# A change to a kernel

A Trainium2 kernel in raw Bass. Each change is traced through the code before it is run; then its result is given, and at the end why.

## The inputs

From the reference program:

~~~python
D_MODEL = 1024
BATCH = 1
SEQ = 256
DEPTH = 2
CHUNK = 64
N_A_LAYERS = DEPTH // 2
N_B_LAYERS = DEPTH - N_A_LAYERS
M_HEADS = 4
M_QK_DIM = D_MODEL // (2 * M_HEADS)
M_V_DIM = D_MODEL // M_HEADS
M_QK_WIDTH = M_HEADS * M_QK_DIM
M_V_WIDTH = M_HEADS * M_V_DIM
M_IN_WIDTH = 2 * M_QK_WIDTH + 2 * M_V_WIDTH + 2 * M_HEADS
GATE_SOFTCAP = 15.0
MH_NORM_EPS = 1e-6
A_HEADS = 16
A_KV_HEADS = 4
A_HEAD_DIM = D_MODEL // A_HEADS
A_GROUP = A_HEADS // A_KV_HEADS
A_KV_WIDTH = A_KV_HEADS * A_HEAD_DIM
WINDOW = 128
WINDOW_CHUNKS = WINDOW // CHUNK
ROPE_THETA = 10000.0
N_EXPERTS = 16
N_GROUPS = 4
EXPERTS_PER_GROUP = N_EXPERTS // N_GROUPS
TOP_K = 2
D_FF_EXPERT = D_MODEL // 2
DN_ALPHA = (2.0 * DEPTH) ** 0.25
DN_BETA = (8.0 * DEPTH) ** -0.25
LN_EPS = 1e-5
kernel_name = 'yoco_mlstm_swa_sink_grouped_moe_deepnorm'
~~~

The reference program's inputs, by name, type and shape:

~~~text
x: float32 [1, 256, 1024]
w_in_a: float32 [1, 1024, 3080]
b_gates_a: float32 [1, 8]
mh_norm_a: float32 [1, 1024]
w_out_a: float32 [1, 1024, 1024]
w_kv_shared: float32 [1024, 512]
w_q_b: float32 [1, 1024, 1024]
sinks_b: float32 [1, 16]
w_out_b: float32 [1, 1024, 1024]
w_router: float32 [1024, 16]
b_router: float32 [16]
w_gu: float32 [2, 16, 1024, 1024]
w_down: float32 [2, 16, 512, 1024]
ln_g: float32 [2, 2, 1024]
ln_b: float32 [2, 2, 1024]
~~~

## The kernel

This version passes the check below. Parts that the changes do not touch are left out, as marked.

~~~python
import concourse.bass as bass
from concourse import mybir
from contextlib import ExitStack
F32 = mybir.dt.float32
I32 = mybir.dt.int32
BF16 = mybir.dt.bfloat16
ACT = mybir.ActivationFunctionType
ALU = mybir.AluOpType
AX_X = mybir.AxisListType.X
SEQ, D = 256, 1024
P = 128
NT = SEQ // P
KC = D // P
HALF = 512
M_HEADS, M_V = 4, 256
M_QK = 128
QK_W, V_W = M_HEADS * M_QK, M_HEADS * M_V
A_HEADS, A_KV, DH, CHUNK = 16, 4, 64, 64
PAIRS = A_HEADS // 2
KV_W = A_KV * DH
EXPERTS, GROUPS, FF = 16, 4, 512
# ... lines 22 to 24 left out
BLOCK = 32
GW = 32 + M_HEADS
START = 2
ROUND_OPS = 6
QUADS = EXPERTS // 4
# ... lines 30 to 32 left out
TOP = 2
LN_EPS, MH_EPS = 1e-5, 1e-6
LOW = -1.0e30
TAKEN = 2.0e30
RING = 22
U_QK, U_V, U_O, U_WO = 0, 4, 8, 12
U_MOE = [16, 122]
U_KV, U_Q, U_WOB = 112, 114, 118
# ... lines 41 to 44 left out
def build(nc, x, w_in_a, b_gates_a, mh_norm_a, w_out_a, w_kv_shared, w_q_b, sinks_b, w_out_b,
          w_router, b_router, w_gu, w_down, ln_g, ln_b, rope, out):
    ctx = ExitStack()
    with ctx:
        def sb(name, shape, dt=F32):
            return ctx.enter_context(nc.sbuf_tensor(name, shape, dt))
        def sem(name):
            return ctx.enter_context(nc.semaphore(name))
        ring = [sb(f"ring{n}", [P, 2, D]) for n in range(RING)]
        ident = sb("ident", [P, P])
        tri = sb("tri", [P, P])
        misc = sb("misc", [P, 8])
        ones, token_no, b_gate, extra_f = misc[:, 0:1], misc[:, 1:2], misc[0:GW, 2:3], misc[:, 4:8]
        rank16 = sb("rank16", [P, EXPERTS])
        rank4 = rank16[:, EXPERTS - GROUPS:EXPERTS]
# ... lines 60 to 63 left out
        hT = sb("hT", [P, KC, SEQ])
        bufA = sb("bufA", [P, 2048])
        bufB = sb("bufB", [P, 2048])
        bufC = sb("bufC", [P, 1536])
        v_shift = sb("v_shift", [P, NT, KV_W])
        w_rt = sb("w_rt", [P, KC, EXPERTS])
        b_rt = sb("b_rt", [P, EXPERTS])
        sink = sb("sink", [P, A_HEADS // 2])
        cs = sb("cs", [P, NT, DH])
        st = sb("st", [P, 160])
# ... lines 74 to 92 left out
        pick = [bufC[:, n * 256:(n + 1) * 256].rearrange("p (t e s) -> p t e s", t=NT, e=4) for n in range(2)]
# ... lines 94 to 102 left out
        r_logit = bufC[:, 1376:1408]
        r_prob = bufC[:, 1408:1440].rearrange("p (t e) -> p t e", t=NT)
        r_sums = bufC[:, 1440:1472].rearrange("p (n e) -> p n e", n=2)
        w_norm = [v_shift[:, 1, 128:256].rearrange("p (k e) -> p k e", k=KC), w_rt]
        norm_col = sb("norm_col", [P, 2, 2, KC])
        w_sum = sb("w_sum", [P, 2, 2, EXPERTS])
        r_sel = st[:, 64:96].rearrange("p (t e) -> p t e", t=NT)
        r_a = st[:, 96:128].rearrange("p (t e) -> p t e", t=NT)
        r_s = st[:, 128:160]
        ro = bufC[:, 1280:1376].rearrange("p (a n) -> p a n", a=3)
        r_low = ro[:, 0, :].rearrange("p (t e) -> p t e", t=NT)
        r_cut = ro[:, 1, :].rearrange("p (t e) -> p t e", t=NT)
        oh = ro[:, 2, :].rearrange("p (t e) -> p t e", t=NT)
        top8 = sb("top8", [P, NT, 8])
        seek = sb("seek", [P, NT, 8])
        pos = sb("pos", [P, EXPERTS, NT])
        lane_no = sb("lane_no", [P, P])
        block_no = sb("block_no", [P, EXPERTS])
        gate = sb("gate", [P, EXPERTS, NT])
        extra = sb("extra", [P, 2], I32)
        ln = st[:, 0:40].rearrange("p (t n) -> p t n", t=NT)
# ... lines 124 to 130 stand in the diff
        freed = sem("freed")
        x_in = [[sem(f"x_in{j}{t}") for t in range(NT)] for j in range(2)]
        gates_w_in, params_in = sem("gates_w_in"), sem("params_in")
# ... lines 134 to 141 stand in the diff
        gates_done, gates_read = sem("gates_done"), sem("gates_read")
        v_done, v_sb = sem("v_done"), sem("v_sb")
# ... lines 144 to 151 left out
        mix_done = sem("mix_done")
        ln_rows, ln_std_in, ln_std, ln_ready = sem("ln_rows"), sem("ln_std_in"), sem("ln_std"), sem("ln_ready")
# ... lines 154 to 159 stand in the diff
        heT_sb, back_sb = sem("heT_sb"), sem("back_sb")
        mh_used, num_sb, std_ready, rms_in, rms_std, gated = (
# ... lines 162 to 165 left out
        ov = [{n: sem(f"ov{l}_{n}") for n in ("w_in", "w_used", "pick", "x", "xs", "gu", "silu", "he", "t",
# ... lines 167 to 174 left out
        dch, ach = sem("dch"), sem("ach")
        stored = sem("stored")
        block = ctx.enter_context(nc.Block())
        def slot(i):
            return ring[i % RING], ring_in[i % RING]
# ... lines 180 to 186 stand in the diff
        def _(sp):
            def free_slot(i):
# ... lines 189 to 272 left out
        def _(pool):
# ... lines 274 to 306 left out
            for hd in range(M_HEADS):
                pool.wait_ge(w_exp, hd + 1)
                for blk in range(2):
                    d = wts[:, hd, 256 * blk:256 * blk + P]
                    nc.gpsimd.tensor_tensor(d, d, tri[:, :], ALU.mult).then_inc(w_masked, 1)
# ... lines 312 to 318 left out
        def _(pe):
            mm = nc.tensor.matmul
# ... lines 321 to 330 left out
            def stay_awake(bank, n):
                for _ in range(n):
                    mm(pb[bank][:, :], ident[:, :], ident[:, 0:1].to_broadcast([P, HALF]), start=True, stop=True)
            def turn_sum(l, t, j):
                pe.wait_ge(summed, 4 * l + 2 * t + j + 1)
# ... lines 336 to 346 stand in the diff
                    turn(h, n, t, j, bank0)
            def wait_hT(n, t):
                pe.wait_ge(hT_act, 3 * n + t + 2)
                if t:
                    pe.wait_ge(hT_dve, n + 1)
            def project(i0, t, c, bank, done, between={}, frees=False):
                for k in range(KC):
                    if k in between:
                        between[k]()
                    if t == 0 and c == 0 and k % 2 == 0:
                        need(i0 + k // 2)
                    last = mm(pb[bank][:, :], hT[:, k, t * P:(t + 1) * P],
                              slot(i0 + k // 2)[0][:, k % 2, c * HALF:(c + 1) * HALF], start=k == 0, stop=k == KC - 1)
                    if frees and k == 0:
                        last.then_inc(freed, 1)
                    if t == 1 and c == 1 and k in (1, 3, 5):
                        last.then_inc(freed, 1)
                last.then_inc(done, 1)
# ... lines 365 to 367 left out
            def ln_bcast(l, which, g0, b0):
                r = 2 * l + which
                for c in range(2):
                    bcast_row(g0 + c, r, c)
# ... lines 372 to 387 stand in the diff
            for j in range(2):
                for t in range(NT):
                    pe.wait_ge(x_in[j][t], 16)
                    turn(h, 0, t, j, 4)
            for k in range(KC):
                if k % 2 == 0:
                    need(U_QK + k // 2)
                if k % 4 == 0:
                    pe.wait_ge(hT_act, 1 + k // 2)
                    pe.wait_ge(hT_dve, 1)
# ... lines 398 to 463 left out
            for c in range(2):
                project(U_WO, 0, c, c, mix_done, frees=c == 0)
            pe.wait_ge(gated, 2)
            for j in range(2):
# ... lines 468 to 511 stand in the diff
                            last = nc.tensor.transpose(to, rows_of(h, t, k), table)
                        else:
                            last = mm(to, rows_of(h, t, k), table, start=True, stop=True)
                    last.then_inc(x_got, 1)
                def gate_up(u):
                    m, g = u // 4, u % 4
                    pe.wait_ge(he_ready, E0 + u)
                    for k in range(KC):
# ... lines 520 to 522 left out
                            need(u_gu(l, u) + k // 2)
                        if g == 0 and k % 4 == 0:
# ... lines 525 to 532 stand in the diff
                                      slot(u_gu(l, u) + k // 2)[0][:, k % 2, :]
                                      .rearrange("p (a c n) -> p c a n", a=2, c=2)[:, c],
                                      start=k == 0, stop=k == KC - 1)
                        if k % 2:
                            last.then_inc(freed, 1)
                def turn_table(m):
                    pe.wait_ge(pickg_ready, Q0 + (m + 1))
                    if m < QUADS - 1:
                        pe.wait_ge(x_sb, x_before(l, m + 1) + 4)
# ... lines 542 to 545 left out
                def down(u):
                    pe.wait_ge(heT_sb, E0 + (u + 1))
                    for t in range(NT):
                        pe.wait_ge(y_sb[t], (E0 + u) * 2 - START)
# ... lines 550 to 564 left out
                def scatter(m):
                    pe.wait_ge(back_sb, Q0 + (m + 1))
                    for t in range(NT):
                        pe.wait_ge(y_sb[t], (E0 + 4 * m) * 2 + (8 - START))
                        for c in range(2):
                            ins = mm(pb[4 + 2 * t + c][:, :], back[:, t * P:(t + 1) * P],
                                     ye[t][:, c * HALF:(c + 1) * HALF], start=False, stop=m == QUADS - 1,
# ... lines 572 to 580 stand in the diff
                    u, more = 4 * m, m + 1 < QUADS
# ... lines 582 to 694 left out
            def score(t):
                pe.wait_ge(qT_sb, 4 * t + 4)
                for (tt, par, jj) in SC_ORDER:
# ... lines 698 to 700 left out
                    for gg in range(2):
                        for ci in range(2):
                            g, c = 2 * jj + gg, 2 * t + ci
                            lo = max(0, c - 1) * CHUNK
                            hi = (c + 1) * CHUNK
# ... lines 706 to 746 left out
            project(U_WOB, 0, 0, 0, mix_done, {4: second_scores})
            project(U_WOB, 0, 1, 1, mix_done, {2: lambda: turn_probs(4), 4: lambda: attend(4),
                                            6: lambda: turn_probs(6)})
# ... lines 750 to 757 stand in the diff
            A = nc.scalar.activation
            n_ach = [0]
            def link(ins):
                n_ach[0] += 1
                ins.then_inc(ach, 1)
                act.wait_ge(ach, n_ach[0])
            for first in (x_sb, silu_done):
                act.sem_inc(first, START)
# ... lines 766 to 774 left out
            def take_hT(n, t, bank0):
                for j in range(t, 2):
                    act.wait_ge(turned, 4 * n + 2 * t + j + 1)
                    A(hT[:, 4 * j:4 * j + 4, t * P:(t + 1) * P],
                      pb[bank0 + 2 * t + j][:, :].rearrange("p (k n) -> p k n", k=4), ACT.Copy).then_inc(hT_act, 1)
            def ln_std_part(n, t):
                act.wait_ge(ln_std_in, NT * n + t + 1)
                A(ln[:, t, 15:16], ln[:, t, 14:15], ACT.Sqrt).then_inc(ln_std, 1)
# ... lines 783 to 802 left out
            for g in range(8):
                act.wait_ge(freed, U_V)
                A(qkT[:, g, :], pb[g // 2][:, (g % 2) * SEQ:(g % 2 + 1) * SEQ], ACT.Copy,
                  scale=1.0 if g < 4 else float(M_QK) ** -0.5).then_inc(qk_sb, 1)
# ... lines 807 to 813 left out
            for n, bank in enumerate((5, 6, 7, 4)):
                act.wait_ge(v_done, n + 1)
                A(val[:, n // 2, (n % 2) * HALF:(n % 2 + 1) * HALF], pb[bank][:, :], ACT.Copy).then_inc(v_sb, 1)
            act.wait_ge(d2a, 2)
            A(st[:, 8:16], st[:, 8:16], ACT.Exp).then_inc(a2d, 1)
            for hd in range(M_HEADS):
                act.wait_ge(w_arg, 2 * hd + 2)
                A(wts[:, hd, :], wts[:, hd, :], ACT.Exp).then_inc(w_exp, 1)
            def o_gate(n, bank):
                act.wait_ge(o_done, n + 1)
                A(gate_o[:, n // 2, (n % 2) * HALF:(n % 2 + 1) * HALF], pb[bank][:, :], ACT.Sigmoid).then_inc(o_sb, 1)
# ... lines 825 to 828 left out
            for hd in range(M_HEADS):
                act.wait_ge(num_done, hd + 1)
                for t in range(NT):
                    c = t * M_HEADS + hd
                    A(wts[:, hd, t * P:t * P + M_V], pb[hd][:, t * M_V:(t + 1) * M_V], ACT.Square,
                      scale=st[:, 16 + c:17 + c], accum_out=st[:, 24 + c:25 + c]).then_inc(sq_done, 1)
                    act.wait_ge(sq_done, hd * 2 + t + 1)
            act.wait_ge(rms_in, 1)
            A(st[:, 32:40], st[:, 32:40], ACT.Sqrt).then_inc(rms_std, 1)
            act.wait_ge(std_ready, 1)
            for t in range(NT):
                for hd in range(M_HEADS):
                    c = 40 + t * M_HEADS + hd
                    A(val[:, t, hd * M_V:(hd + 1) * M_V], pb[hd][:, t * M_V:(t + 1) * M_V], ACT.Copy,
                      scale=st[:, c:c + 1]).then_inc(num_sb, 1)
            o_gate(2, 5)
# ... lines 845 to 864 stand in the diff
                    g = u % 4
                    act.wait_ge(freed, u_dn(l, u) + 2)
                    for t in range(NT):
                        A(ye[t][g * BLOCK:(g + 1) * BLOCK, HALF:2 * HALF],
                          pb[2][64 + t * BLOCK:64 + (t + 1) * BLOCK, :], ACT.Copy).then_inc(y_sb[t], 1)
# ... lines 870 to 877 stand in the diff
                        A(ln_row[n][:, c * HALF:(c + 1) * HALF], pb[bank][:, :], ACT.Copy).then_inc(rows_sb, 1)
# ... lines 879 to 881 left out
                for m in range(QUADS):
# ... lines 883 to 924 left out
            for t in range(NT):
# ... lines 926 to 929 left out
                A(v_shift[64:128, t, :], pb[4 + t][0:64, KV_W:2 * KV_W], ACT.Copy).then_inc(v_split, 1)
            for b in range(2):
                act.wait_ge(kT_done, b + 1)
                A(kT[:, 2 * b:2 * b + 2, :].rearrange("p g n -> p (g n)"), pb[4 + b][:, :], ACT.Copy).then_inc(kT_sb, 1)
# ... lines 934 to 940 left out
            def exps(n):
# ... lines 942 to 947 left out
                for s in range(4):
                    A(prob[n % 2][:, s * P:(s + 1) * P], pb[b][:, s * P:(s + 1) * P], ACT.Exp,
                      bias=st[:, o + 4 + s:o + 5 + s], scale=float(DH) ** -0.5, accum_out=st[:, o + 12 + s:o + 13 + s]
                      ).then_inc(e_done, 1)
                A(st[:, o + 8:o + 12], st[:, o + 8:o + 12], ACT.Exp).then_inc(e_done, 1)
            take_qT(0)
            for n in range(4):
                exps(n)
# ... lines 956 to 965 stand in the diff
            V = nc.vector
            n_dch = [0]
            def link(ins):
                n_dch[0] += 1
                ins.then_inc(dch, 1)
                dve.wait_ge(dch, n_dch[0])
            def take_hT(n, t, bank0):
                if t == 0:
                    return
                dve.wait_ge(turned, 4 * n + 2 * t + 1)
                V.tensor_copy(hT[:, 0:4, t * P:(t + 1) * P], pb[bank0 + 2 * t][:, :].rearrange("p (k n) -> p k n", k=4)
                              ).then_inc(hT_dve, 1)
# ... lines 978 to 980 left out
            def fold_norm(l):
# ... lines 982 to 987 left out
                V.tensor_reduce(w_sum[:, l, 0, :], by_k(w), AX_X, ALU.add).then_inc(router_ready, 1)
            def ln_half(n, t, c, src, bank0):
                dve.wait_ge(mix_done, 4 * n + 2 * t + c + 1)
                cc = slice(c * HALF, (c + 1) * HALF)
                V.scalar_tensor_tensor(out=src[:, t, cc], in0=h[:, t, cc], scalar=ALPHA,
                                       in1=pb[bank0 + 2 * t + c][:, :], op0=ALU.mult, op1=ALU.add).then_inc(summed, 1)
                dve.wait_ge(summed, 2 * n + 2 * t + c + 1)
                link(V.bn_stats(ln[:, t, 6 * c:6 * c + 6], src[:, t, cc]))
            def ln_apply(t, c, src, b_banks):
# ... lines 997 to 1009 stand in the diff
            def ln_tile(n, t, src, g_banks, b_banks, turns=0, whole=True):
                link(V.bn_aggr(ln[:, t, 12:14], ln[:, t, 0:12]))
                V.tensor_scalar(ln[:, t, 14:15], ln[:, t, 13:14], LN_EPS, None, ALU.add).then_inc(ln_std_in, 1)
# ... lines 1013 to 1024 left out
            for first in (pick_ready, pickg_ready, he_ready, heT_sb, back_sb, y_sb[0], y_sb[1]):
                dve.sem_inc(first, START)
            V.memset(seek[:, :, :], LOW)
            dve.wait_ge(turned, 2)
            V.tensor_copy(hT[:, 0:4, P:2 * P], pb[6][:, :].rearrange("p (k n) -> p k n", k=4)).then_inc(hT_dve, 1)
# ... lines 1030 to 1037 left out
            V.tensor_tensor(lane[5], lane[1], lane[2], ALU.subtract).then_inc(lanes_ready, 1)
# ... lines 1039 to 1044 left out
            for hd in range(M_HEADS):
                mb = pb[5 + hd // 2][:, (hd % 2) * SEQ:(hd % 2 + 1) * SEQ]
                V.tensor_scalar(wts[:, hd, 0:SEQ], mb, st[:, hd:hd + 1], 0.0, ALU.add, ALU.min).then_inc(w_arg, 1)
# ... lines 1048 to 1054 left out
            dve.wait_ge(cols_in, 16 * 4)
# ... lines 1056 to 1062 left out
            V.reciprocal(st[:, 16:24], st[:, 40:48]).then_inc(den_inv, 1)
            dve.wait_ge(sq_done, 8)
            V.tensor_scalar(st[:, 32:40], st[:, 24:32], 1.0 / M_V, MH_EPS, ALU.mult, ALU.add).then_inc(rms_in, 1)
            dve.wait_ge(rms_std, 1)
            link(V.reciprocal(st[:, 40:48], st[:, 32:40]))
            V.tensor_tensor(st[:, 40:48], st[:, 40:48], st[:, 16:24], ALU.mult).then_inc(std_ready, 1)
            dve.wait_ge(mh_bcast, 1)
            for t in range(NT):
                for c, bank in ((0, 7), (1, 4)):
# ... lines 1072 to 1074 left out
                    link(V.tensor_tensor(gate_o[:, t, cc], gate_o[:, t, cc], pb[bank][:, :], ALU.mult))
                    ins = V.tensor_tensor(val[:, t, cc], val[:, t, cc], gate_o[:, t, cc], ALU.mult)
# ... lines 1077 to 1139 stand in the diff
                link(V.tensor_tensor(r_sel, oh, r_prob, ALU.mult))
                link(V.reduce_sum(r_s[:, 0:2], r_sel, AX_X))
# ... lines 1142 to 1148 stand in the diff
                link(V.tensor_scalar(extra_f[:, 1:2], extra_f[:, 0:1], float(BLOCK), None, ALU.is_gt))
                for r in range(2, P // BLOCK):
                    link(V.tensor_scalar(extra_f[:, 2:3], extra_f[:, 0:1], float(r * BLOCK), None, ALU.is_gt))
                    link(V.tensor_tensor(extra_f[:, 1:2], extra_f[:, 1:2], extra_f[:, 2:3], ALU.add))
                V.tensor_copy(extra[:, l:l + 1], extra_f[:, 1:2]).then_inc(lists, 1)
# ... lines 1154 to 1156 left out
            def make_dest():
# ... lines 1158 to 1169 left out
                for g in range(1, GROUPS):
                    link(V.scalar_tensor_tensor(out=d_step, in0=d_free, scalar=float(g * BLOCK), in1=total[:, :, :, g],
                                                op0=ALU.is_ge, op1=ALU.mult))
                    link(V.tensor_tensor(d_free, d_free, d_step, ALU.add))
                link(V.tensor_reduce(d_sum, by_expert(st[:, 96:128]), AX_X, ALU.add))
                link(V.scalar_tensor_tensor(out=d_step, in0=d_sum, scalar=1.0, in1=d_free, op0=ALU.subtract, op1=ALU.mult))
                link(V.tensor_tensor(dest[:, :, :], d_in, d_step, ALU.subtract))
            def make_perm(m):
# ... lines 1178 to 1187 stand in the diff
                for c in range(2):
                    for t in range(NT):
                        for jh in range(2):
                            q_in, q_out = 32 * (2 * c + t), 32 * (2 * c + jh)
                            last = V.transpose(heT[to][q_out:q_out + 32, :].rearrange("p (k s) -> p k s", k=FC)[:, :, t * BLOCK:(t + 1) * BLOCK],
                                               act_g[n][q_in:q_in + 32, jh * P:(jh + 1) * P].rearrange("p (a k) -> p k a", k=FC))
                return last
            def experts(l):
                Q0, E0 = QUADS * l + START, EXPERTS * l + START
# ... lines 1197 to 1199 left out
                def take_table(m):
                    dve.wait_ge(table_done, QUADS * l + m + 1)
                    V.tensor_copy(back, pb[3][:, 0:2 * P]).then_inc(back_sb, 1)
                def turn_inner(u):
                    dve.wait_ge(he_ready, E0 + (u + 1))
                    turn_blocks(u % 2, u == EXPERTS - 1).then_inc(heT_sb, 1)
                def take_y(u):
                    g = u % 4
                    dve.wait_ge(freed, u_dn(l, u) + 2)
# ... lines 1209 to 1221 stand in the diff
                make_dest()
                dve.wait_ge(lists, l + 1)
# ... lines 1224 to 1226 left out
                for m in range(QUADS):
                    u, more = 4 * m, m + 1 < QUADS
                    if m == 0:
                        dve.wait_ge(pick_ready, Q0 + 1)
                    make_pickg(m).then_inc(pickg_ready, 1)
                    if more:
                        make_perm(m + 1).then_inc(pick_ready, 1)
# ... lines 1234 to 1276 left out
            def overflow(l, rounds):
                s = ov[l]
                with dve.If(rounds > 0):
                    dve.wait_ge(mix_done, 4 * (2 * l + 1) + 4)
                    with dve.Fori(0, rounds) as j:
                        done = j * (EXPERTS + ROUND_OPS)
                        V.tensor_scalar(pos[:, :, :], pos[:, :, :], float(BLOCK), None, ALU.subtract).then_inc(s["dve"], 1)
# ... lines 1284 to 1289 left out
                        V.tensor_scalar(near[:, :, :], near[:, :, :], 1.0, 1.0e6, ALU.subtract, ALU.mult).then_inc(s["dve"], 1)
                        dve.wait_ge(s["dve"], done + 4)
                        V.tensor_tensor(near[:, :, :], near[:, :, :], pos[:, :, :], ALU.add).then_inc(s["dve"], 1)
                        dve.wait_ge(s["dve"], done + 5)
                        V.tensor_scalar(near[:, :, 1], near[:, :, 1], float(BLOCK), None, ALU.add).then_inc(s["dve"], 1)
                        with dve.Fori(0, EXPERTS) as e:
# ... lines 1296 to 1299 left out
                            make_pickg1(e).then_inc(s["pick"], 1)
# ... lines 1301 to 1306 left out
                            dve.wait_ge(s["w_used"], n * (KC + FC) + (KC + FC + START))
                            V.tensor_copy(ye1[0:64, 0:HALF], pb[2][0:64, :])
                            V.tensor_copy(ye1[0:64, HALF:2 * HALF], pb[2][64:128, :]).then_inc(s["ys"], 1)
                    dve.wait_ge(s["z"], rounds * EXPERTS + START)
# ... lines 1311 to 1317 stand in the diff
                for t in range(NT):
                    moe_norm(2 * l + 1, t)
            moe(0)
            for t in range(NT):
                take_hT(3, t, 4)
# ... lines 1323 to 1411 left out
~~~

## The check

Each version is built for the chip and then run in the instruction-level simulator with its race detector on. The run must end, and the outputs must be finite and agree with the reference within bounds. A version can fail by a data race, a semaphore race, a deadlock, NaN or inf, wrong values, a read of memory that it has not written, or a refusal by the build. The simulator fills memory that was never written with NaN and refuses most reads of bytes that still belong to an earlier tile.

## Change 1, to the kernel above

~~~diff
--- before.py
+++ after.py
@@ -124,7 +124,9 @@
         count = st[:, 0:64]
         d_free, d_sum, d_step, d_in = [st[:, 64 + 8 * n:72 + 8 * n].rearrange("p (m t) -> p m t", t=NT) for n in range(4)]
         d_old = st[:, 128:160]
+        raw = [bufC[:, 1472 + 32 * n:1504 + 32 * n] for n in range(NT)]
         near = st[:, 64:96].rearrange("p (e t) -> p e t", t=NT)
+        warm = sb("warm", [P, 8])
         dest = sb("dest", [P, QUADS, NT])
         pb = [ctx.enter_context(nc.psum_tensor(f"pb{n}", [P, HALF], F32)) for n in range(8)]
         ring_in = [sem(f"ring_in{n}") for n in range(RING)]
@@ -134,8 +136,8 @@
         rows_in, rows_part, rows_ready = sem("rows_in"), sem("rows_part"), sem("rows_ready")
         gate_zero = sem("gate_zero")
         consts, counted = sem("consts"), sem("counted")
-        cols_in, router_ready, summed, x_dve, sums_done = (
-            sem("cols_in"), sem("router_ready"), sem("summed"), sem("x_dve"), sem("sums_done"))
+        cols_in, router_ready, summed, x_dve = (
+            sem("cols_in"), sem("router_ready"), sem("summed"), sem("x_dve"))
         turned = sem("turned")
         hT_dve, hT_act = sem("hT_dve"), sem("hT_act")
         qk_sb = sem("qk_sb")
@@ -154,6 +156,7 @@
         logits, rt_exp_in, rt_exp, chosen, placed, lists = (
             sem("logits"), sem("rt_exp_in"), sem("rt_exp"), sem("chosen"), sem("placed"), sem("lists"))
         pick_ready, pickg_ready = sem("pick_ready"), sem("pickg_ready")
+        pick_early = sem("pick_early")
         x_got, x_sb = sem("x_got"), sem("x_sb")
         table_done = sem("table_done")
         silu_done, he_ready = sem("silu_done"), sem("he_ready")
@@ -180,7 +183,7 @@
         def landed(i):
             return 16 * (i // RING + 1)
         def x_before(l, m):
-            return START + 14 * l + (4 * m - 2 if m else 0)
+            return START + 15 * l + (4 * m - 1 if m else 0)
         SCB = [[[0, 1], [4, 5]], [[2, 3], [6, 7]]]
         SC_ORDER = [(t, par, jj) for t in range(NT) for jj in range(2) for par in range(2)]
         @block.sync
@@ -336,11 +339,15 @@
                 turn(h, 2 + 2 * l, t, j, 0)
             def route_rows(l, t, ks):
                 for k in ks:
-                    last = mm(pb[0][:, t * EXPERTS:(t + 1) * EXPERTS], hT[:, k, t * P:(t + 1) * P], w_norm[l][:, k, :],
+                    last = mm(pb[1 + t][:, 0:EXPERTS], hT[:, k, t * P:(t + 1) * P], w_norm[l][:, k, :],
                               start=k == 0, stop=k == KC - 1)
-                    if t == 0 and k == 0:
+                    if t and k == 0:
                         last.then_inc(freed, 1)
                 return last
+            def place(l, t):
+                pe.wait_ge(chosen, 2 * l + t + 1)
+                mm(pb[1 + t][:, 16:32], tri[:, :], oh[:, t, :], start=True, stop=True)
+                mm(pb[1 + t][:, 32:48], ones[:, 0:1].to_broadcast([P, P]), oh[:, t, :], start=True, stop=True).then_inc(placed, 1)
             def turn_h(n, ln_no, t, bank0):
                 for j in range(2):
                     pe.wait_ge(ln_ready, 2 * (NT * ln_no + t) + j + 1)
@@ -372,16 +379,16 @@
                     last = bcast_row(b0 + c, 4 + r, c)
                 last.then_inc(ln_rows, 1)
             def before_moe(l):
-                def first_tile():
+                def first_turns():
                     for j in range(2):
                         turn_sum(l, 0, j)
-                def sums():
-                    turn_sum(l, 1, 0)
+                def first_rows():
                     pe.wait_ge(router_ready, l + 1)
                     wait_hT(2 + 2 * l, 0)
-                    mm(pb[0][:, 32:64], ones[:, 0:1].to_broadcast([P, P]), w_sum[:, l, :, :].rearrange("p n e -> p (n e)"),
-                       start=True, stop=True).then_inc(sums_done, 1)
-                return {1: first_tile, 6: sums}
+                    mm(pb[1][:, 64:96], ones[:, 0:1].to_broadcast([P, P]), w_sum[:, l, :, :].rearrange("p n e -> p (n e)"),
+                       start=True, stop=True)
+                    route_rows(l, 0, range(KC)).then_inc(logits, 1)
+                return {2: first_turns, 5: first_rows}, {5: lambda: place(l, 0), 7: lambda: turn_sum(l, 1, 0)}
             for first in (x_got, ov[0]["w_used"], ov[1]["w_used"], ov[0]["z"], ov[1]["z"]):
                 pe.sem_inc(first, START)
             pe.wait_ge(consts, NCONST)
@@ -468,44 +475,27 @@
                 turn(val, 1, 1, j, 0)
             ln_bcast(0, 0, 4, 6)
             wait_hT(1, 1)
-            project(U_WO, 1, 0, 2, mix_done)
-            project(U_WO, 1, 1, 3, mix_done, before_moe(0))
+            early, late = before_moe(0)
+            project(U_WO, 1, 0, 2, mix_done, early)
+            project(U_WO, 1, 1, 3, mix_done, late)
             def moe(l):
-                pe.wait_ge(hT_dve, 3 + 2 * l)
-                route_rows(l, 0, range(0, 4))
-                turn_sum(l, 1, 1)
-                route_rows(l, 0, range(4, KC))
-                route_rows(l, 1, range(0, 4))
-                wait_hT(2 + 2 * l, 1)
-                route_rows(l, 1, range(4, KC)).then_inc(logits, 1)
                 def seed(t, c):
                     pe.wait_ge(ln_ready, 2 * (2 * NT * l + t) + c + 1)
                     mm(pb[4 + 2 * t + c][:, :], alpha_i[:, :], h[:, t, c * HALF:(c + 1) * HALF],
                        start=True, stop=False, skip_group_check=True)
-                stay_awake(1, 2)
-                pe.wait_ge(ln_ready, 2 * (2 * NT * l + 1) + 1)
-                for c in range(2):
-                    seed(0, c)
-                stay_awake(1, 2)
-                pe.wait_ge(chosen, l + 1)
-                for t in range(NT):
-                    mm(pb[1][:, t * 16:(t + 1) * 16], tri[:, :], oh[:, t, :], start=True, stop=True)
-                mm(pb[1][:, 32:64], ones[:, 0:1].to_broadcast([P, P]), ro[:, 2, :], start=True, stop=True).then_inc(placed, 1)
-                pe.wait_ge(ln_ready, 2 * (2 * NT * l + 1) + 2)
-                seed(1, 0)
                 Q0, E0 = QUADS * l + START, EXPERTS * l + START
                 def gather(m, f, bank):
                     half, t = f // 2, f % 2
-                    if f == 0:
+                    if m == 0 and f == 0:
+                        pe.wait_ge(pick_early, l + 1)
+                    elif f == (0 if m else 1):
                         pe.wait_ge(pick_ready, Q0 + (m + 1))
                     if m and f == 1:
                         pe.wait_ge(back_sb, Q0 + m - 1)
                     if m:
                         pe.wait_ge(x_sb, x_before(l, m) + 2 * half)
-                    elif f == 2:
+                    elif f == 3:
                         pe.wait_ge(counted, l + 1)
-                    elif f == 3:
-                        pe.wait_ge(x_sb, x_before(l, 0) + 1)
                     for k in range(4 * half, 4 * half + 4):
                         to, table = pb[bank][:, (k % 4) * P:(k % 4 + 1) * P], pick[m % 2][:, t, :, :].rearrange("p e s -> p (e s)")
                         if m:
@@ -525,8 +515,9 @@
                             if m:
                                 pe.wait_ge(x_sb, x_before(l, m) + 2 * (k // 4 + 1))
                             else:
-                                pe.wait_ge(x_sb, x_before(l, 0) + (k // 4 + 1))
-                                pe.wait_ge(x_dve, 2 * l + (k // 4 + 1))
+                                pe.wait_ge(x_sb, x_before(l, 0) + 3)
+                                if k:
+                                    pe.wait_ge(x_dve, l + 1)
                         for c in range(2):
                             last = mm(pb[0][c * 64:(c + 1) * 64, :].rearrange("p (a n) -> p a n", a=2),
                                       xe[m % 2][:, k, g * SLOTS:(g + 1) * SLOTS],
@@ -572,9 +563,23 @@
                                      skip_group_check=True)
                             if m == QUADS - 1:
                                 ins.then_inc(mix_done, 1)
+                gather(0, 0, 0)
+                turn_sum(l, 1, 1)
+                gather(0, 2, 1)
+                pe.wait_ge(hT_dve, 3 + 2 * l)
+                route_rows(l, 1, range(0, 4))
+                wait_hT(2 + 2 * l, 1)
+                route_rows(l, 1, range(4, KC)).then_inc(logits, 1)
+                stay_awake(3, 2)
+                pe.wait_ge(ln_ready, 2 * (2 * NT * l + 1) + 1)
+                for c in range(2):
+                    seed(0, c)
                 stay_awake(3, 1)
-                for f, bank in enumerate((3, 2, 1, 3)):
-                    gather(0, f, bank)
+                place(l, 1)
+                pe.wait_ge(ln_ready, 2 * (2 * NT * l + 1) + 2)
+                seed(1, 0)
+                gather(0, 1, 3)
+                gather(0, 3, 2)
                 gate_up(0)
                 seed(1, 1)
                 for m in range(QUADS):
@@ -750,8 +755,9 @@
             attend(6)
             ln_bcast(1, 0, 4, 6)
             pe.wait_ge(outT_sb, 4)
-            project(U_WOB, 1, 0, 2, mix_done)
-            project(U_WOB, 1, 1, 3, mix_done, before_moe(1))
+            early, late = before_moe(1)
+            project(U_WOB, 1, 0, 2, mix_done, early)
+            project(U_WOB, 1, 1, 3, mix_done, late)
             moe(1)
         @block.scalar
         def _(act):
@@ -845,20 +851,15 @@
             take_hT(1, 0, 0)
             o_gate(3, 6)
             take_hT(1, 1, 0)
-            take_hT(2, 0, 0)
-            ln_std_part(0, 0)
-            take_hT(2, 1, 0)
-            ln_std_part(0, 1)
             def moe(l):
-                A(extra_f[:, 3:4], ones[:, 0:1], ACT.Exp)
-                act.wait_ge(rt_exp_in, l + 1)
-                for t in range(NT):
-                    A(r_prob[:, t, :], r_logit[:, t * EXPERTS:(t + 1) * EXPERTS], ACT.Exp, bias=r_s[:, t:t + 1], scale=-1.0,
-                      accum_out=r_s[:, 2 + t:3 + t]).then_inc(rt_exp, 1)
+                def exps_of(t):
+                    act.wait_ge(rt_exp_in, 2 * l + t + 1)
+                    A(r_prob[:, t, :], r_logit[:, 0:EXPERTS], ACT.Exp, bias=r_s[:, 0:1], scale=-1.0,
+                      accum_out=r_s[:, 2:3]).then_inc(rt_exp, 1)
                 Q0, E0 = QUADS * l + START, EXPERTS * l + START
                 def take_x(m, f, bank=1):
                     half, t = f // 2, f % 2
-                    act.wait_ge(x_got, (Q0 + m) * 4 + f + 1 - 3 * START)
+                    act.wait_ge(x_got, (Q0 + m) * 4 + (f if m else (0, 2, 1)[f]) + 1 - 3 * START)
                     A(xe[m % 2][:, 4 * half:4 * half + 4, :].rearrange("p k (e t s) -> p k e t s", e=4, t=NT)[:, :, :, t, :],
                       pb[bank][:, :].rearrange("p (k e s) -> p k e s", k=4, e=4), ACT.Copy).then_inc(x_sb, 1)
                 def take_y(u):
@@ -870,8 +871,18 @@
                 def silu(u):
                     act.wait_ge(freed, u_gu(l, u) + 4)
                     A(act_g[u % 2], pb[0][:, 0:256], ACT.Silu).then_inc(silu_done, 1)
-                take_x(0, 0, 3)
+                take_hT(2 + 2 * l, 0, 0)
+                ln_std_part(2 * l, 0)
+                A(warm[:, 0:1], ones[:, 0:1], ACT.Exp)
+                exps_of(0)
+                A(warm[:, 1:2], ones[:, 0:1], ACT.Sqrt)
+                take_x(0, 0, 0)
+                take_hT(2 + 2 * l, 1, 0)
+                ln_std_part(2 * l, 1)
+                A(warm[:, 2:3], ones[:, 0:1], ACT.Exp)
                 take_x(0, 2, 1)
+                exps_of(1)
+                take_x(0, 1, 3)
                 def take_row(n):
                     act.wait_ge(rows_done, 2 * l + n + 1)
                     for c, bank in ((0, 1), (1, 3)):
@@ -956,10 +967,6 @@
             take_qT(1)
             for n in range(4, 8):
                 exps(n)
-            take_hT(4, 0, 0)
-            ln_std_part(2, 0)
-            take_hT(4, 1, 0)
-            ln_std_part(2, 1)
             moe(1)
         @block.vector
         def _(dve):
@@ -997,13 +1004,69 @@
                 cc = slice(c * HALF, (c + 1) * HALF)
                 V.scalar_tensor_tensor(out=h[:, t, cc], in0=src[:, t, cc], scalar=ln[:, t, 16:17],
                                        in1=pb[b_banks[c]][:, :], op0=ALU.mult, op1=ALU.add).then_inc(ln_ready, 1)
+            def route(l, t):
+                mean, rstd, shift = ln[:, t, 12:13], ln[:, t, 16:17], r_cut[:, t, :]
+                nl, hi = r_logit[:, 0:EXPERTS], r_logit[:, 0:8].rearrange("p (q a) -> p q a", a=2)
+                link(V.tensor_scalar(shift, r_sums[:, 0, :], mean, rstd, ALU.mult, ALU.mult))
+                V.tensor_scalar(ln[:, t, 17:18], rstd, -1.0, None, ALU.mult)
+                link(V.tensor_tensor(shift, shift, r_sums[:, 1, :], ALU.subtract))
+                dve.wait_ge(logits, 2 * l + t + 1)
+                link(V.scalar_tensor_tensor(out=nl, in0=pb[1 + t][:, 0:EXPERTS], scalar=ln[:, t, 17:18], in1=shift,
+                                            op0=ALU.mult, op1=ALU.add))
+                V.tensor_reduce(r_s[:, 0:1], nl, AX_X, ALU.min).then_inc(rt_exp_in, 1)
+                if t:
+                    ln_apply(1, 0, h, (6, 7))
+                dve.wait_ge(rt_exp, 2 * l + t + 1)
+                link(V.reciprocal(r_s[:, 4:5], r_s[:, 2:3]))
+                link(V.scalar_tensor_tensor(out=r_sel[:, t, :], in0=r_prob[:, t, :], scalar=r_s[:, 4:5], in1=b_rt[:, :],
+                                            op0=ALU.mult, op1=ALU.add))
+                s4 = r_sel[:, t, :].rearrange("p (q a b) -> p q a b", a=2, b=2)
+                sums = r_s[:, 8:20].rearrange("p (q a) -> p q a", a=3)
+                V.tensor_tensor(sums[:, :, 0:2], s4[:, :, :, 0], s4[:, :, :, 1], ALU.add)
+                link(V.tensor_tensor(hi, s4[:, :, :, 0], s4[:, :, :, 1], ALU.max))
+                link(V.tensor_tensor(sums[:, :, 2], hi[:, :, 0], hi[:, :, 1], ALU.add))
+                gs, key = r_logit[:, 16:20], r_logit[:, 24:28]
+                link(V.reduce_max(gs.rearrange("p (q o) -> p q o", o=1), sums, AX_X))
+                link(V.reduce_max(r_s[:, 0:1], gs, AX_X))
+                link(V.scalar_tensor_tensor(out=key, in0=gs, scalar=r_s[:, 0:1], in1=rank4, op0=ALU.is_equal, op1=ALU.mult))
+                link(V.reduce_max(r_s[:, 2:3], key, AX_X))
+                pen, inside = r_s[:, 8:12], r_s[:, 20:24]
+                V.tensor_scalar(inside, key, r_s[:, 2:3], None, ALU.is_equal)
+                link(V.tensor_scalar(pen, key, r_s[:, 2:3], 1.0, ALU.is_equal, ALU.subtract))
+                q4 = lambda ap: ap.rearrange("p (q a) -> p q a", a=4)
+                b4 = lambda ap: ap.rearrange("p (q o) -> p q o", o=1).to_broadcast([P, 4, 4])
+                link(V.scalar_tensor_tensor(out=q4(r_low[:, t, :]), in0=b4(pen), scalar=-LOW, in1=q4(r_sel[:, t, :]),
+                                            op0=ALU.mult, op1=ALU.add))
+                link(V.max(top8[:, t, :], r_low[:, t, :]))
+                link(V.tensor_copy(seek[:, t, 0:TOP], top8[:, t, 0:TOP]))
+                link(V.match_replace(r_cut[:, t, :], seek[:, t, :], r_low[:, t, :], TAKEN))
+                V.scalar_tensor_tensor(out=q4(oh[:, t, :]), in0=q4(r_cut[:, t, :]), scalar=TAKEN, in1=b4(inside),
+                                       op0=ALU.is_equal, op1=ALU.mult).then_inc(chosen, 1)
+                if t:
+                    ln_apply(1, 1, h, (6, 7))
+            def places(l, t):
+                dve.wait_ge(placed, 2 * l + t + 1)
+                if t == 0:
+                    V.tensor_copy(raw[t], pb[1 + t][:, 16:48])
+                link(V.tensor_tensor(r_a[:, t, :], pb[1 + t][:, 16:32], oh[:, t, :], ALU.mult))
+                if t == 0:
+                    make_pick(t).then_inc(pick_early, 1)
+                else:
+                    make_pick(t).then_inc(pick_ready, 1)
+                    V.tensor_copy(raw[t], pb[1 + t][:, 16:48]).then_inc(counted, 1)
+            def make_pick(t):
+                counted = r_a[:, t, :].rearrange("p (g i) -> p i g", i=QUADS)[:, 0].rearrange("p (g o) -> p g o", o=1)
+                return V.tensor_tensor(pick[0][:, t, :, :], lane_no[:, 1:BLOCK + 1].rearrange("p (e s) -> p e s", e=1)
+                                       .to_broadcast([P, 4, BLOCK]), counted.to_broadcast([P, 4, BLOCK]), ALU.is_equal)
             def mixer_norm(l):
                 n, turns = 2 * l, 4 * (2 + 2 * l)
                 ln_sum(n, 0, h, 0)
                 ln_tile(n, 0, h, (4, 5), (6, 7), turns + 2)
+                dve.wait_ge(logits, 2 * l + 1)
+                link(V.tensor_copy(bufC[:, 1440:1472], pb[1][:, 64:96]))
+                route(l, 0)
                 ln_half(n, 1, 0, h, 0)
-                dve.wait_ge(sums_done, l + 1)
-                V.tensor_copy(bufC[:, 1440:1472], pb[0][:, 32:64])
+                places(l, 0)
                 take_hT(2 + 2 * l, 1, 0)
                 ln_half(n, 1, 1, h, 0)
                 ln_tile(n, 1, h, (4, 5), (6, 7), turns + 4, False)
@@ -1077,63 +1140,6 @@
                 ins.then_inc(gated, 1)
                 take_hT(1, t, 0)
             mixer_norm(0)
-            def route(l):
-                def b3(ap, n):
-                    return ap.rearrange("p (t o) -> p t o", o=1).to_broadcast([P, NT, n])
-                dve.wait_ge(logits, l + 1)
-                for t in range(NT):
-                    nl = r_logit[:, t * EXPERTS:(t + 1) * EXPERTS]
-                    link(V.scalar_tensor_tensor(out=nl, in0=r_sums[:, 0, :], scalar=ln[:, t, 12:13],
-                                                in1=pb[0][:, t * EXPERTS:(t + 1) * EXPERTS], op0=ALU.mult, op1=ALU.subtract))
-                    last = V.scalar_tensor_tensor(out=nl, in0=nl, scalar=ln[:, t, 16:17], in1=r_sums[:, 1, :],
-                                                  op0=ALU.mult, op1=ALU.subtract)
-                link(last)
-                V.tensor_reduce(r_s[:, 0:2], r_logit.rearrange("p (t e) -> p t e", t=NT), AX_X, ALU.min
-                                ).then_inc(rt_exp_in, 1)
-                ln_apply(1, 0, h, (6, 7))
-                dve.wait_ge(rt_exp, NT * (l + 1))
-                link(V.reciprocal(r_s[:, 4:6], r_s[:, 2:4]))
-                for t in range(NT):
-                    last = V.scalar_tensor_tensor(out=r_sel[:, t, :], in0=r_prob[:, t, :], scalar=r_s[:, 4 + t:5 + t],
-                                                  in1=b_rt[:, :], op0=ALU.mult, op1=ALU.add)
-                link(last)
-                s4 = st[:, 64:96].rearrange("p (q a b) -> p q a b", a=2, b=2)
-                hi = r_logit[:, 0:16].rearrange("p (q a) -> p q a", a=2)
-                sums = r_s[:, 8:32].rearrange("p (q a) -> p q a", a=3)
-                V.tensor_tensor(sums[:, :, 0:2], s4[:, :, :, 0], s4[:, :, :, 1], ALU.add)
-                link(V.tensor_tensor(hi, s4[:, :, :, 0], s4[:, :, :, 1], ALU.max))
-                link(V.tensor_tensor(sums[:, :, 2], hi[:, :, 0], hi[:, :, 1], ALU.add))
-                gs = r_logit[:, 16:24].rearrange("p (t g) -> p t g", t=NT)
-                link(V.reduce_max(r_logit[:, 16:24].rearrange("p (q o) -> p q o", o=1), sums, AX_X))
-                key = r_logit[:, 24:32].rearrange("p (t g) -> p t g", t=NT)
-                link(V.reduce_max(r_s[:, 0:2], gs, AX_X))
-                for t in range(NT):
-                    last = V.scalar_tensor_tensor(out=key[:, t, :], in0=gs[:, t, :], scalar=r_s[:, t:t + 1], in1=rank4,
-                                                  op0=ALU.is_equal, op1=ALU.mult)
-                link(last)
-                link(V.reduce_max(r_s[:, 2:4], key, AX_X))
-                pen, inside = r_s[:, 8:16], r_s[:, 16:24]
-                for t in range(NT):
-                    V.tensor_scalar(inside[:, 4 * t:4 * t + 4], key[:, t, :], r_s[:, 2 + t:3 + t], None, ALU.is_equal)
-                    last = V.tensor_scalar(pen[:, 4 * t:4 * t + 4], key[:, t, :], r_s[:, 2 + t:3 + t], 1.0,
-                                           ALU.is_equal, ALU.subtract)
-                link(last)
-                q4 = lambda ap: ap.rearrange("p (q a) -> p q a", a=4)
-                b4 = lambda ap: ap.rearrange("p (q o) -> p q o", o=1).to_broadcast([P, 8, 4])
-                link(V.scalar_tensor_tensor(out=q4(ro[:, 0, :]), in0=b4(pen), scalar=-LOW, in1=q4(st[:, 64:96]),
-                                            op0=ALU.mult, op1=ALU.add))
-                for t in range(NT):
-                    last = V.max(top8[:, t, :], r_low[:, t, :])
-                link(last)
-                link(V.tensor_copy(seek[:, :, 0:TOP], top8[:, :, 0:TOP]))
-                for t in range(NT):
-                    last = V.match_replace(r_cut[:, t, :], seek[:, t, :], r_low[:, t, :], TAKEN)
-                link(last)
-                V.scalar_tensor_tensor(out=q4(ro[:, 2, :]), in0=q4(ro[:, 1, :]), scalar=TAKEN, in1=b4(inside),
-                                       op0=ALU.is_equal, op1=ALU.mult).then_inc(chosen, 1)
-                ln_apply(1, 1, h, (6, 7))
-                dve.wait_ge(placed, l + 1)
-                link(V.tensor_tensor(r_a, pb[1][:, 0:32].rearrange("p (t e) -> p t e", t=NT), oh, ALU.mult))
             def weigh(l):
                 def b3(ap, n):
                     return ap.rearrange("p (t o) -> p t o", o=1).to_broadcast([P, NT, n])
@@ -1142,7 +1148,7 @@
                 link(V.reciprocal(r_s[:, 2:4], r_s[:, 0:2]))
                 link(V.tensor_tensor(gate[:, :, :].rearrange("p e t -> p t e"), r_sel, b3(r_s[:, 2:4], 16), ALU.mult))
             def take_x(l, f, bank):
-                dve.wait_ge(x_got, (QUADS * l + START) * 4 + f + 1 - 3 * START)
+                dve.wait_ge(x_got, (QUADS * l + START) * 4 + 4 - 3 * START)
                 V.tensor_copy(xe[0][:, 4 * (f // 2):4 * (f // 2) + 4, :].rearrange("p k (e t s) -> p k e t s", e=4, t=NT)[:, :, :, f % 2, :],
                               pb[bank][:, :].rearrange("p (k e s) -> p k e s", k=4, e=4)).then_inc(x_dve, 1)
             def count_rounds(l):
@@ -1178,10 +1184,6 @@
                 return V.tensor_tensor(pick[m % 2].rearrange("p t e s -> p t (e s)"),
                                        lane_no[:, :].rearrange("p (t s) -> p t s", t=1).to_broadcast([P, NT, P]),
                                        dest[:, m, :].rearrange("p (t o) -> p t o", o=1).to_broadcast([P, NT, P]), ALU.is_equal)
-            def make_pick(m):
-                counted = r_a.rearrange("p t (g i) -> p i t g", i=QUADS)[:, m].rearrange("p t (g o) -> p t g o", o=1)
-                return V.tensor_tensor(pick[m % 2], lane_no[:, 1:BLOCK + 1].rearrange("p (t e s) -> p t e s", t=1, e=1)
-                                       .to_broadcast([P, NT, 4, BLOCK]), counted.to_broadcast([P, NT, 4, BLOCK]), ALU.is_equal)
             def make_pickg(m):
                 return V.tensor_tensor(pickg, pick[m % 2], of_quad(gate, m), ALU.mult)
             def turn_blocks(n, to):
@@ -1209,13 +1211,15 @@
                     for t in range(NT):
                         V.tensor_copy(ye[t][g * BLOCK:(g + 1) * BLOCK, 0:HALF],
                                       pb[2][t * BLOCK:(t + 1) * BLOCK, :]).then_inc(y_sb[t], 1)
-                make_pick(0).then_inc(pick_ready, 1)
-                V.reduce_max(extra_f[:, 0:1], pb[1][:, 32:64], AX_X)
-                V.tensor_scalar(count, pb[1][:, 0:64], float(BLOCK), None, ALU.min).then_inc(counted, 1)
+                places(l, 1)
+                dve.wait_ge(counted, l + 1)
+                link(V.tensor_tensor(r_low[:, 0, :], raw[0][:, 16:32], raw[1][:, 16:32], ALU.max))
+                V.reduce_max(extra_f[:, 0:1], r_low[:, 0, :], AX_X)
+                V.tensor_scalar(count.rearrange("p (a t e) -> p t a e", a=2, t=NT),
+                                bufC[:, 1472:1536].rearrange("p (t a e) -> p t a e", a=2, t=NT), float(BLOCK), None, ALU.min)
                 link(V.tensor_scalar(pos[:, :, :].rearrange("p e t -> p t e"), r_a, 1.0, None, ALU.subtract))
-                take_x(l, 1, 2)
-                take_x(l, 3, 3)
                 weigh(l)
+                take_x(l, 3, 2)
                 if l == 0:
                     fold_norm(1)
                 count_rounds(l)
@@ -1311,7 +1315,7 @@
                     dve.wait_ge(s["gs"], 4)
                     V.tensor_copy(extra_f[:, 2:3], extra_f[:, 1:2])
             def moe(l):
-                route(l)
+                route(l, 1)
                 rounds = experts(l)
                 overflow(l, rounds)
                 dve.wait_ge(rows_sb, 4 * (l + 1))
~~~

### Trace

1. The hunks, in order.
   - Names: `raw` = bufC columns 1472:1536, `warm` [P, 8]. Semaphore `sums_done` is removed and `pick_early` added.
   - `x_before`: 15 per layer.
   - PE: `route_rows` to bank 1+t, `place(l, t)` to bank 1+t, `before_moe` returns two dicts, sums go to `pb[1][:, 64:96]`.
   - PE `moe`: gathers in order f = 0, 2, 1, 3 on banks 0, 1, 3, 2, with new waits in `gather` and `gate_up`.
   - ACT: `take_hT`, `ln_std_part`, `exps_of` and `take_x` reordered inside `moe`.
   - DVE: `route(l, t)`, `places`, a per-tile `make_pick`, `count` rebuilt from `raw`, one DVE `take_x`.

2. Space and bounds. `raw[1]` ends at 1472+32+32 = 1536, exactly the width of `bufC`. `warm` adds 32 bytes per partition. Printed tensors: ring 180224, hT, bufA and bufB 24576, bufC 6144, v_shift 2048, about 213 KB so far. `h` and others are left out, so the total cannot be formed. The semaphore count is unchanged. No overflow follows from the printed lines.

3. `freed`. Is an increment lost or early? `project` frees three slots of the last weight at k = 1, 3, 5. The fourth came from `route_rows` with t == 0. That call now runs inside the projection to bank 2, where the slot is still needed. The condition is now `if t and k == 0`, and t = 1 runs in `moe`, after both projections. It is still one per layer, in the same place among the counts. Closed.

4. PE against the others at l = 0, n = 2. At k = 2 `first_turns` waits for `summed` 1 and 2, from `ln_sum(0, 0, h, 0)`, which needs only tile 0's earlier `mix_done`. The transposes go to banks 0 and 1 while bank 2's group is open. At k = 5 `wait_hT(2, 0)` needs hT_act 8, from ACT's `take_hT(2, 0, 0)`, now first in its `moe`. ACT writes hT columns 0:128; the running projection reads 128:256. Then `logits` becomes 1.

5. Onward. DVE's `ln_tile` waits for turned 10 and for ACT's `ln_std_part(0, 0)`, both available. It copies the sums, runs `route(0, 0)` and signals `rt_exp_in` 1. ACT's `exps_of(0)` answers, and `chosen` becomes 1. PE waits for that at k = 5 of bank 3's projection. DVE goes on to `ln_half(0, 1, 0)`, whose `mix_done` 3 came at the end of bank 2's projection. Then `places(0, 0)` needs `placed` 1, given at that k = 5. PE's `turn_sum(0, 1, 0)` at k = 7 needs summed 3, already produced. No cycle here.

6. Second half. PE: gather(0, 0, 0) needs `pick_early` 1, issued by `places(0, 0)`. Then `turn_sum(0, 1, 1)` needs summed 4; DVE reaches it after `take_hT(2, 1, 0)`, which needs turned 11 from k = 7. ACT does `take_x(0, 0, 0)`, then `take_hT(2, 1, 0)` on turned 12, then `ln_std_part(0, 1)`. `take_x(0, 2, 1)` needs the second gather, which PE issues before waiting for hT. `exps_of(1)` needs logits 2, and PE reaches that `route_rows` once hT_dve is 3 and hT_act is 9. `place(0, 1)` needs chosen 2; DVE needs rt_exp 2 first. Seeds need ln_ready 3 and 4 from `route(0, 1)`, issued before `places(0, 1)`. Layer 1 adds 2 to the paired counts and 1 to `pick_early` and `counted`. Closed.

7. Bank 1: do sums, logits, places and a gather collide? Before `first_rows`, ACT's reading of the transpose in bank 1 ended (hT_act 8). The sums are one finished matmul, so the next start=True clearing the bank's written-bits, which the Trainium skill's PSUM page says leaves data intact, costs nothing. DVE reads after `logits`; both reads are linked before `chosen`, so `place` cannot meet them. After `chosen`, DVE reads bank 2 for `ln_half`, a different bank. gather(0, 2, 1) overwrites all of bank 1. Does it wait for `raw[0]`'s copy? The copy and the product precede the `make_pick` that gives `pick_early`; the engine-queue section of that page gives VectorE strict FIFO, and the product is linked behind the copy. Closed.

8. Banks 0, 2, 3. gather(0, 0, 0) takes bank 0 after hT_act covers its last reader; `gate_up` rewrites it after `x_sb` reaches three more. Bank 2: transposed sum read by DVE (hT_dve 3), then logits, then `place`, then gather(0, 3, 2), held by `elif f == 3: pe.wait_ge(counted, l + 1)`; `counted` is on the copy of `raw[1]`, after the linked product. Bank 3: `stay_awake(3, 2)` follows `wait_hT(2, 1)`, so ACT has finished; gather(0, 1, 3) is next there. Seeds on 4, 5 and 6 keep their `ln_ready` waits.

9. `x_got` and `x_sb`. x_got starts at 2. For l = 0, m = 0 the ACT thresholds are 8 + (0, 2, 1)[f] + 1 − 6: f = 0 gives 3, f = 2 gives 4, f = 1 gives 5, matching the issue order. DVE waits for 8 + 4 − 6 = 6, the fourth. ACT adds 3 for m = 0 and 4 for each later m, so 15; `x_before(0, 1)` = 2 + 3 = 5, `x_before(0, 3)` = 13, `x_before(1, 0)` = 17. In `gate_up`, k = 0 needs f = 0 and 1 (both ACT), and k = 4 also needs f = 3, guarded by `x_dve` l + 1. Right.

10. Gather inputs. f = 0 and 2 read tile 0 of `h`, normalised by `ln_tile` with whole left true before `pick_early`. f = 1 has `elif f == (0 if m else 1)` on pick_ready, signalled after `ln_apply(1, 1, ...)`; f = 3 follows on the same queue. For m ≥ 1 the wait stays at f = 0.

11. `route` arithmetic. The old value was ((s0·mean − x)·rstd − s1). The new one is x·(−rstd) + (s0·mean·rstd − s1), which is equal. `ln[:, t, 17:18]` is written between two linked instructions; its reader comes after the second link on the FIFO. Column 17 lies in the tile's 20; use of it in left-out lines is unknown. Two fp32 pointer scalars share a dtype, as the VectorE page requires. Only one input of each instruction is PSUM.

12. Scratch reuse between tiles. `hi` overlays `nl` only after `rt_exp`; `pen` r_s 8:12 overlays `sums` 8:20 after the linked reduction; `inside` 20:24 is apart. Tile 1 rewrites r_s 0 and r_logit after tile 0's last linked reads, and ACT's accumulator write of r_s 2 waits for `rt_exp_in`, later than those reads. `shift` in `r_cut[:, t]` is dead before `match_replace`. `r_sel[:, 0]`, `oh[:, 0]` and `r_a[:, 0]` survive: tile 1 writes only index 1.

13. `count`. Old order: positions t0, t1, totals t0, t1. `raw[t]` is positions then totals; "(t a e) -> p t a e" into "(a t e) -> p t a e" restores the old order. Totals are raw[n][:, 16:32], and their maximum matches the old reduction over 32 values. `count` overwrites `ln` only after `ln_apply` and, behind it on the same queue, the linked product of `places(l, 1)`. All 64 columns are written.

14. Earlier writes. `pick[0]` and the routing scratch are written from the last two projections on. At layer 1 `outT_sb` 4 is waited for before them, so attention's results are complete. The aliases of `xe` and of bufC in lines 74 to 102 are left out, so a remaining alias there cannot be decided; no printed reader is alive at that point.

15. Weighing. The riskiest new access is gather(0, 2, 1) over bank 1 with no wait of its own; it closes on `make_pick(t).then_inc(pick_early, 1)` behind the linked read. Counts, banks, order and arithmetic all agree, and no cycle was found. The left-out aliases and total space remain as residual doubt. The forecast is a pass.

Verdict before the run: it passes the check (chance of passing: 82 in 100).

### Result

The version passed the check. It also gave the right result on a Trainium2 chip.

## Why change 1 passed

A near version failed with a data race:

~~~text
PsumBankConflict: PSUM bank conflict (core 0): DVE READ(pb1) and the earlier PE WRITE(pb1) both use PSUM bank 1, partitions 0-31, and nothing orders them: the earlier instruction is PE instruction #252 and engine DVE is only synchronized with PE instructions through #244.
Prior Instruction I-1119 :  PE Matmult out=[dt.float32@pb1_set:[[512, 128], [1, 16]]] in=[dt.float32@v_shift_set+496:[[512, 128], [1, 16]], dt.float32@hT_set+1792:[[2048, 128], [1, 128]]] start_tensor_calc=False stop_tensor_calc=True tile_size=(128, 128) tile_position=(0, 0)  update:S[logits]++1
[cut]
~~~

From that version to this one:

~~~diff
--- before.py
+++ after.py
@@ -127,4 +127,5 @@
         raw = [bufC[:, 1472 + 32 * n:1504 + 32 * n] for n in range(NT)]
         near = st[:, 64:96].rearrange("p (e t) -> p e t", t=NT)
+        warm = sb("warm", [P, 8])
         dest = sb("dest", [P, QUADS, NT])
         pb = [ctx.enter_context(nc.psum_tensor(f"pb{n}", [P, HALF], F32)) for n in range(8)]
@@ -136,6 +137,6 @@
         gate_zero = sem("gate_zero")
         consts, counted = sem("consts"), sem("counted")
-        cols_in, router_ready, summed, x_dve, sums_done = (
-            sem("cols_in"), sem("router_ready"), sem("summed"), sem("x_dve"), sem("sums_done"))
+        cols_in, router_ready, summed, x_dve = (
+            sem("cols_in"), sem("router_ready"), sem("summed"), sem("x_dve"))
         turned = sem("turned")
         hT_dve, hT_act = sem("hT_dve"), sem("hT_act")
@@ -386,5 +387,5 @@
                     wait_hT(2 + 2 * l, 0)
                     mm(pb[1][:, 64:96], ones[:, 0:1].to_broadcast([P, P]), w_sum[:, l, :, :].rearrange("p n e -> p (n e)"),
-                       start=True, stop=True).then_inc(sums_done, 1)
+                       start=True, stop=True)
                     route_rows(l, 0, range(KC)).then_inc(logits, 1)
                 return {2: first_turns, 5: first_rows}, {5: lambda: place(l, 0), 7: lambda: turn_sum(l, 1, 0)}
@@ -873,11 +874,11 @@
                 take_hT(2 + 2 * l, 0, 0)
                 ln_std_part(2 * l, 0)
-                A(misc[:, 3:4], ones[:, 0:1], ACT.Exp)
+                A(warm[:, 0:1], ones[:, 0:1], ACT.Exp)
                 exps_of(0)
-                A(misc[:, 3:4], ones[:, 0:1], ACT.Sqrt)
+                A(warm[:, 1:2], ones[:, 0:1], ACT.Sqrt)
                 take_x(0, 0, 0)
                 take_hT(2 + 2 * l, 1, 0)
                 ln_std_part(2 * l, 1)
-                A(misc[:, 3:4], ones[:, 0:1], ACT.Exp)
+                A(warm[:, 2:3], ones[:, 0:1], ACT.Exp)
                 take_x(0, 2, 1)
                 exps_of(1)
@@ -1062,5 +1063,5 @@
                 ln_sum(n, 0, h, 0)
                 ln_tile(n, 0, h, (4, 5), (6, 7), turns + 2)
-                dve.wait_ge(sums_done, l + 1)
+                dve.wait_ge(logits, 2 * l + 1)
                 link(V.tensor_copy(bufC[:, 1440:1472], pb[1][:, 64:96]))
                 route(l, 0)
~~~

The sums and tile 0's logits share bank 1: `pb[1][:, 64:96]` and `pb[1 + t][:, 0:EXPERTS]`. The columns are disjoint, but that does not help. The message orders accesses by bank and partitions, and the Trainium skill's PSUM page says the same for two engines on one bank and quadrant.

In the near version the sums matmul itself raised `sums_done`. The vector engine could then run `V.tensor_copy(bufC[:, 1440:1472], pb[1][:, 64:96])` while the eight matmuls of `route_rows(l, 0, range(KC))` were still writing bank 1. The message fits: #252 carries `S[logits]++1`, the last of the eight. 252 − 8 = 244 is likely the sums matmul, the last one the vector engine was ordered behind. The reading instruction is cut; it is likely that copy.

The passing version reads only after `dve.wait_ge(logits, 2 * l + 1)`. That increment sits on the eighth matmul, and the Trainium skill says matmuls complete in program order, so the sums matmul is covered too.

The next writer of the bank, `place(l, 0)`, waits for `chosen`. That follows the linked copy and the linked read of the logits.

The trace in hindsight. The forecast was right. Step 7 decided it: "DVE reads after `logits`; both reads are linked before `chosen`" closes exactly the access that failed in the near version. Step 15 ranked gather(0, 2, 1) as riskiest instead; the run of the near version shows the sums read to be a place that did break.

Step 8 has one false phrase: "gather(0, 1, 3) is next there". After `stay_awake(3, 2)`, `stay_awake(3, 1)` writes bank 3 first. All three are matmuls on one queue, so nothing changes.

The recounted thresholds 3, 4, 5, 6 for `x_got` and 5, 13, 17 for `x_before` hold.

Steps 2, 11 and 14 left total space, other uses of column 17 and the aliases in left-out lines open; the pass settles them for this run.

To carry over. When a change puts two matmul results in one PSUM bank, check that the other engine's read waits for the last matmul written there before the read, not just for the one that produced its columns; then check that the bank's next writer waits for the read.
